# A change to a kernel

A Trainium2 kernel in raw Bass. Each change is traced through the code before it is run; then its result is given, and at the end why.

## The inputs

From the reference program:

~~~python
D_MODEL = 1024
BATCH = 1
SEQ = 1024
DEPTH = 2
N_A_LAYERS = DEPTH // 2
N_B_LAYERS = DEPTH - N_A_LAYERS
HG_HEADS = 8
HG_DK = 128
HG_DV = D_MODEL // HG_HEADS
HG_KEY_WIDTH = HG_HEADS * HG_DK
HG_VAL_WIDTH = HG_HEADS * HG_DV
HG_CHUNK = 64
SWA_Q_HEADS = 16
SWA_KV_HEADS = 4
SWA_GROUP = SWA_Q_HEADS // SWA_KV_HEADS
SWA_HEAD_DIM = 64
SWA_WIDTH = SWA_Q_HEADS * SWA_HEAD_DIM
SWA_KV_WIDTH = SWA_KV_HEADS * SWA_HEAD_DIM
WINDOW = 128
SWA_BLOCK = WINDOW
MEM_TOKENS = 256
MEM_HEADS = 4
MEM_HEAD_DIM = 128
MEM_WIDTH = MEM_HEADS * MEM_HEAD_DIM
ROPE_THETA = 10000.0
NORM_EPS = 1e-6
A_IN_SPLITS = (HG_KEY_WIDTH, HG_KEY_WIDTH, HG_VAL_WIDTH, HG_VAL_WIDTH, MEM_WIDTH, MEM_WIDTH)
B_IN_SPLITS = (SWA_WIDTH, SWA_WIDTH, MEM_WIDTH, MEM_WIDTH)
A_IN_WIDTH = sum(A_IN_SPLITS)
B_IN_WIDTH = sum(B_IN_SPLITS)
A_OUT_WIDTH = HG_VAL_WIDTH + MEM_WIDTH
B_OUT_WIDTH = SWA_WIDTH + MEM_WIDTH
kernel_name = "yoco_hgrn2_swa_sink_memory_trunk"
_drawn_inputs = setup_inputs
def setup_inputs(seed: int = 0) -> dict:
    key = jax.random.key(seed)
    ks = jax.random.split(key, 20)
    def nrm(k, shape, scale):
        return jax.random.normal(k, shape, jnp.float32) * scale
    x = nrm(ks[0], (BATCH, SEQ, D_MODEL), 1.0)
    mem = nrm(ks[1], (BATCH, MEM_TOKENS, D_MODEL), 1.0)
    offsets = jax.random.randint(ks[2], (BATCH, 1), 0, 4096, dtype=jnp.int32)
    positions = offsets + jnp.arange(SEQ, dtype=jnp.int32)[None, :]
    return {
        "x": x,
        "mem": mem,
        "positions": positions,
        "pre_norm_g": 1.0 + nrm(ks[3], (DEPTH, D_MODEL), 0.02),
        "post_norm_g": 1.0 + nrm(ks[4], (DEPTH, D_MODEL), 0.02),
        "mem_norm_g": 1.0 + nrm(ks[5], (DEPTH, D_MODEL), 0.02),
        "w_mem_kv": nrm(ks[6], (DEPTH, D_MODEL, 2 * MEM_WIDTH), D_MODEL ** -0.5),
        "a_w_in": nrm(ks[7], (N_A_LAYERS, D_MODEL, A_IN_WIDTH), D_MODEL ** -0.5),
        "a_lb_logits": nrm(ks[8], (N_A_LAYERS + 1, HG_KEY_WIDTH), 0.5),
        "a_out_norm_g": 1.0 + nrm(ks[9], (N_A_LAYERS, HG_VAL_WIDTH), 0.02),
        "a_w_out": nrm(ks[10], (N_A_LAYERS, A_OUT_WIDTH, D_MODEL), A_OUT_WIDTH ** -0.5),
        "kv_norm_g": 1.0 + nrm(ks[11], (D_MODEL,), 0.02),
        "w_kv_shared": nrm(ks[12], (D_MODEL, 2 * SWA_KV_WIDTH), D_MODEL ** -0.5),
        "b_w_in": nrm(ks[13], (N_B_LAYERS, D_MODEL, B_IN_WIDTH), D_MODEL ** -0.5),
        "b_sinks": nrm(ks[14], (N_B_LAYERS, SWA_Q_HEADS), 0.5),
        "b_w_out": nrm(ks[15], (N_B_LAYERS, B_OUT_WIDTH, D_MODEL), B_OUT_WIDTH ** -0.5),
    }
def setup_inputs(seed=0):
    import zlib
    import numpy as np
    out = dict(_drawn_inputs(seed))
    spreads = {}
    factors = {'mem_norm_g': 7.435, 'a_out_norm_g': 10.677, 'kv_norm_g': 17.197, 'b_sinks': 48.527}
    for name, (base, spread) in spreads.items():
        noise = np.random.default_rng([zlib.crc32(name.encode()), seed]).standard_normal(out[name].shape)
        drawn = base * np.exp(spread * noise) if base else spread * noise
        out[name] = __import__('jax').numpy.asarray(drawn.astype(out[name].dtype))
    for name, factor in factors.items():
        out[name] = (out[name] * factor).astype(out[name].dtype)
    return out
~~~

## The kernel

This version passes the check below. Parts that the changes do not touch are left out, as marked.

~~~python
from contextlib import ExitStack
import numpy as np
import concourse.bass as bass
from concourse import mybir
F32 = mybir.dt.float32
F32R = mybir.dt.float32r
I32 = mybir.dt.int32
U8 = mybir.dt.uint8
ACT = mybir.ActivationFunctionType
ALU = mybir.AluOpType
AX = mybir.AxisListType
P = 128
D = 1024
T = 1024
KB = D // P
HALF = 512
HEADS = 8
CH = T // P
LEVELS = 7
MT = 256
MH = 4
EB = 12
GROUPS = 4
DH = 64
# ... lines 25 to 31 left out
N_AM = N_H + 4 * HEADS
N_AO = N_AM + 4 * MH
N_K = N_AO + KB
# ... lines 35 to 40 stand in the diff
        self.n = base + 4 * stage + i
        self.before = base // 2 + 2 * stage + i // 2
# ... lines 43 to 45 left out
def build(nc, x, mem, positions, pre_g, post_g, mem_g, w_mem, a_w_in, lb_logits, out_g, a_w_out, kv_g,
          w_kv, b_w_in, sinks, b_w_out, c_ident, c_level, c_window, c_freq, h_dram, k_dram, out):
    ctx = ExitStack()
    with ctx:
# ... lines 50 to 60 left out
        X = sb("X", [P, 16, T], F32R)
# ... lines 62 to 73 left out
        out_col = sb("out_col", [P, HEADS])
        lb2 = sb("lb2", [P, 2, HEADS])
        lb = sb("lb", [P, HEADS])
        oml = sb("oml", [P, HEADS])
        lbt = sb("lbt", [P, 2, HEADS])
        freq = sb("freq", [P, 1])
        sink_b = sb("sink_b", [P, 4 * GROUPS])
        eps_c = sb("eps_c", [P, 1])
        ST = sb("ST", [P, 2, P])
        EL = sb("EL", [P, CH])
# ... lines 84 to 99 left out
        PT = ar("PT", 9, [P, T])
# ... lines 101 to 104 left out
        RB0 = PT
# ... lines 106 to 122 left out
        OLO = ar("OLO", 0, [P, 8, T], F32R)
# ... lines 124 to 128 left out
        VALL = ar("VALL", 4, [P, CH, 2 * P])
        VG = ar("VG", 6, [P, CH, DH])
# ... lines 131 to 144 left out
        SC = psum("SC", [P, 2, HALF])
        OB = psum("OB", [P, HALF])
        MB = psum("MB", [P, HALF])
        SCF = SC[:, :, :].rearrange("p a t -> p (a t)")
# ... lines 149 to 163 left out
        s_rb0 = sem("s_rb0")
# ... lines 165 to 194 left out
        s_rnl = sem("s_rnl")
        s_rn = sem("s_rn")
        s_on = sem("s_on")
# ... lines 198 to 251 left out
        s_vg = sem("s_vg")
# ... lines 253 to 273 left out
        def _(sp):
            for dst, src in (
# ... lines 276 to 278 left out
                (sink_b[:, :], sinks[0:1, :].to_broadcast([P, 4 * GROUPS])),
# ... lines 280 to 283 left out
            def load(t, src, rows=KB):
                wait(sp, s_wlo, t.n - 1)
                sp.dma_start(w_raw[:, t.slot, 0:rows, :], src).then_inc(s_w_in[t.slot], 16)
            def part(w, at):
                return w[bass.ds(at, 1)].rearrange("a p k c -> (a p) k c")
            def load_head(h):
                for i, which in enumerate((0, 3, 1, 2)):
                    load(Tile(N_H, h, i), part(a_w_in, which * KB + h))
            load_head(0)
            with sp.Fori(1, HEADS) as h:
                load_head(h)
            def load_mem(base, layer, m):
                w, at = (a_w_in, 4 * KB) if layer == 0 else (b_w_in, 2 * KB)
                load(Tile(base, m, 0), part(w, at + MH + m))
                load(Tile(base, m, 1), part(w, at + m))
                load(Tile(base, m, 2), part(w_mem, layer * 2 * MH + m))
                load(Tile(base, m, 3), part(w_mem, layer * 2 * MH + MH + m))
# ... lines 301 to 306 left out
            with sp.Fori(0, MH) as m:
# ... lines 308 to 311 left out
            with sp.Fori(0, GROUPS) as g:
# ... lines 313 to 315 left out
            with sp.Fori(0, MH) as m:
# ... lines 317 to 319 left out
        def _(pe):
            def x_hi(e, half):
                return X[:, e, half * HALF:(half + 1) * HALF]
            def x_lo(e, half):
                return X[:, 8 + e, half * HALF:(half + 1) * HALF]
# ... lines 325 to 333 stand in the diff
                    wh, wl = w_hi[:, t.slot, e, :], w_lo[:, t.slot, e, :]
                    for a, (w, act) in enumerate(((wh, hi), (wh, lo), (wl, hi))):
                        for half in range(2):
                            mm = nc.tensor.matmul(Z[:, t.slot, half * HALF:(half + 1) * HALF], w, act(e, half),
# ... lines 338 to 347 stand in the diff
                    for a, (w, act) in enumerate(((w_hi, MHI), (w_hi, MLO), (w_lo, MHI))):
# ... lines 349 to 351 left out
                for u in between:
# ... lines 353 to 361 left out
            def hgrn_units(r):
                def v_turn(part):
                    def unit():
# ... lines 365 to 372 left out
                    return unit
                def diagonal(part):
# ... lines 375 to 380 stand in the diff
                                                  q_of(r)[:, at:at + P], start=True, stop=True)
                        mm.then_inc(s_diag, 1)
                    return unit
                def level(l):
                    def unit():
                        pe.wait_ge(s_hat, LEVELS * r + l + 1)
                        if l < 2:
                            pe.wait_ge(s_diag_ev, 2 * r + l + 1)
                        else:
                            pe.wait_ge(s_pred, LEVELS * r + l - 1)
                        for c in range(CH):
                            mm = nc.tensor.matmul(SC[:, l % 2, c * 64:(c + 1) * 64], KH[:, l % 2, c * P:(c + 1) * P],
                                                  QH[:, l % 2, c * 64:(c + 1) * 64], start=True, stop=True)
                        mm.then_inc(s_lev, 1)
                    return unit
                def kd_turn(part):
                    def unit():
# ... lines 398 to 406 left out
                    return unit
                def chunk(c):
                    def unit():
# ... lines 410 to 419 left out
                        if c > 0:
                            pe.wait_ge(s_st, (CH - 1) * r + c)
# ... lines 422 to 425 left out
                        if c < CH - 1:
                            nc.tensor.matmul(MB[:, 0:P], KDT[:, c * P:(c + 1) * P], VN[:, c * P:(c + 1) * P],
                                             start=True, stop=True).then_inc(s_stm, 1)
                    return unit
                def norm(part):
                    def unit():
                        pe.wait_ge(s_osq, 2 * r + part + 1)
                        nc.tensor.matmul(SC[:, part, :], ones[:, :], SQ[:, :], start=True, stop=True).then_inc(s_oss, 1)
# ... lines 434 to 443 stand in the diff
            def head_stage(h, units):
                tq, tg, tf, tv = (Tile(N_H, h, i) for i in range(4))
                first = isinstance(h, int) and h == 0
                if not first:
                    pe.wait_ge(s_sg, 10 * h - 3)
                tile(tq, units[0], ready=(lambda e: pe.wait_ge(s_xlo, e + 1)) if first else None)
                if not first:
                    pe.wait_ge(s_tv, h)
                tile(tg, units[1])
                pe.wait_ge(s_silu, 2 * h + 1)
# ... lines 454 to 465 stand in the diff
                    nc.tensor.matmul(MB[:, 0:MT], ones[:, :], MSQ[:, e % 2, :], start=(e == 0), stop=(e == KB - 1))\
                      .then_inc(s_mss, 1)
            def mem_units(layer, m):
                r = MH * layer + m
                def v_turn():
# ... lines 471 to 474 left out
                def scores(j):
                    def unit():
                        if j == 0:
                            pe.wait_ge(s_km, r + 1)
                            pe.wait_ge(s_mq, r + 1)
                        if j >= 2:
                            pe.wait_ge(s_mexp, 4 * r + j - 1)
                        for a in range(2):
                            at = (2 * j + a) * P
                            mm = nc.tensor.matmul(SC[:, j % 2, a * MT:(a + 1) * MT], MQ[:, at:at + P], KM[:, :],
                                                  start=True, stop=True)
                        mm.then_inc(s_msc, 1)
                    return unit
                def turn(j):
                    def unit():
# ... lines 490 to 499 left out
                    return unit
                def values(half):
                    def unit():
                        pe.wait_ge(s_mpt, 4 * r + 2 * half + 2)
                        if half == 1:
                            pe.wait_ge(s_mo, 2 * r + 1)
                        for b in range(2):
                            mm = nc.tensor.matmul(OB[:, :], VM[:, b, :], PTM[:, b, half * HALF:(half + 1) * HALF],
                                                  start=(b == 0), stop=(b == 1))
# ... lines 509 to 515 stand in the diff
                first = isinstance(m, int) and m == 0
                if not first:
                    pe.wait_ge(s_km, r)
                tile(tg, units[0])
                if not first:
                    pe.wait_ge(s_tvm, r)
                tile(tq, units[1])
# ... lines 523 to 525 left out
                mem_tile(tk)
                pe.wait_ge(s_mq, r + 1)
# ... lines 528 to 539 stand in the diff
                    if not (isinstance(s, int) and s == 0 and i < 2):
                        pe.wait_ge(s_y, KB * layer + 4 * s + i - 1)
                    tile(t, rows=EB, lo=o_lo, ready=ready)
                def split(e):
                    pe.wait_ge(s_olo, EB * layer + e + 1)
                r = MH * (layer + 1)
# ... lines 546 to 570 left out
            tile(Tile(N_K, 0, 0), ready=lambda e: pe.wait_ge(s_xlo, KB + e + 1))
# ... lines 572 to 586 left out
            def swa_units(r):
                def scores(b):
                    def unit():
# ... lines 590 to 596 stand in the diff
                            lo = P if b == 0 else 0
                            sc = SC[:, p, :].rearrange("q (h k) -> q h k", h=2)
                            mm = nc.tensor.matmul(sc[:, :, lo:2 * P], QR[:, p, b * P:(b + 1) * P],
                                                  KP[:, :, (b - 1) * P + lo:(b + 1) * P], start=True, stop=True)
                            mm.then_inc(s_sc, 1)
                    return unit
                def turn(b, k):
                    def unit():
                        pe.wait_ge(s_spn, CH * r + b + 1)
                        if b:
                            pe.wait_ge(s_spt, 15 * r + 2 * b - 1 + k)
                        for h in range(4):
                            mm = nc.tensor.transpose(MB[:, h * P:(h + 1) * P],
                                                     SM[:, b % 2, (2 * h + k) * P:(2 * h + k + 1) * P], ident[:, :])
                        mm.then_inc(s_spT, 1)
                    return unit
# ... lines 613 to 619 stand in the diff
                            for k in blocks:
                                heads = PTS[:, k, odd:4:2, :]
                                mm = nc.tensor.matmul(OB[odd * DH:(odd + 1) * DH, 0:2 * P],
# ... lines 623 to 637 stand in the diff
                tile(tiles[0], units[0])
                pe.wait_ge(s_rot, 2 + 2 * g) if not (isinstance(g, int) and g == 0) else pe.wait_ge(s_tvs, 2)
                tile(tiles[1], units[1])
# ... lines 641 to 653 stand in the diff
        def _(act):
            A = nc.scalar.activation
            def w_high(t, scaled=None, rows=slice(0, KB), extra=False):
# ... lines 657 to 660 left out
                A(w_hi[:, t.slot, rows, :], w_raw[:, t.slot, rows, :], ACT.Copy).then_inc(s_whi_x if extra else s_whi, 1)
            def sigmoid(z, tmp, steps, at, clamped, clamp_at):
                A(tmp, z, ACT.Exp, scale=-1.0).then_inc(steps, 1)
                act.wait_ge(clamped, clamp_at)
                A(tmp, tmp, ACT.Ln, bias=1.0).then_inc(steps, 1)
                act.wait_ge(steps, at + 2)
                A(tmp, tmp, ACT.Exp, scale=-1.0).then_inc(steps, 1)
# ... lines 668 to 674 left out
            A(lbt[:, :, :], lb2[:, :, :], ACT.Exp).then_inc(s_lb, 1)
# ... lines 676 to 683 stand in the diff
                A(X[:, e, :], XS[:, e % 2, :], ACT.Copy).then_inc(s_xhi, 1)
            def hgrn_steps(r):
# ... lines 686 to 691 left out
                def level(l):
                    half = 1 << l
                    e = E2[:, l % 2, :].rearrange("p (n f i) -> p n f i", f=2, i=half)
                    act.wait_ge(s_dif, 8 * r + l + 1)
                    A(e[:, :, 0, :], e[:, :, 0, :], ACT.Exp, scale=-1.0)
                    A(e[:, :, 1, :], e[:, :, 1, :], ACT.Exp).then_inc(s_dec, 1)
                def q_decay():
                    act.wait_ge(s_hat, LEVELS * r + 6)
                    A(E2[:, 1, :], CUM[:, :], ACT.Exp).then_inc(s_dec, 1)
                    A(EL[:, :], CUM[:, P - 1:T:P], ACT.Exp).then_inc(s_el, 1)
# ... lines 702 to 712 left out
                def inverse(part):
                    act.wait_ge(s_oss, 2 * r + part + 1)
# ... lines 715 to 736 stand in the diff
                    sigmoid(Z[:, 0, :], T1, s_sg, 10 * h, s_clamp, 3 * h + 1)
                if attend:
# ... lines 739 to 752 stand in the diff
                    square(0)
                if project:
# ... lines 755 to 757 left out
                    A(T1, Z[:, 0, :], ACT.Exp, scale=-1.0).then_inc(s_sg, 1)
                    act.wait_ge(s_clamp, 3 * h + 3)
                    A(T2, T1, ACT.Ln, bias=1.0).then_inc(s_sg, 1)
                    act.wait_ge(s_sg, 10 * h + 8)
                    A(T2, T2, ACT.Exp, scale=-1.0).then_inc(s_sg, 1)
                    act.wait_ge(s_k, h + 1)
                    A(T2, T2, ACT.Ln, scale=oml[:, bass.ds(h, 1)], bias=lb[:, bass.ds(h, 1)]).then_inc(s_sg, 1)
                if attend:
# ... lines 766 to 770 left out
            head_stage(0, True, False)
            with act.Fori(1, HEADS) as h:
                head_stage(h, True, True)
            head_stage(HEADS, False, True)
            def mem_prepare(layer):
# ... lines 776 to 781 left out
                A(RBM[:, :], MB[:, 0:MT], ACT.Ln, scale=1.0 / D, bias=eps_c[:, :]).then_inc(s_rbm, 1)
                act.wait_ge(s_rbm, 2 * layer + 1)
                A(RBM[:, :], RBM[:, :], ACT.Exp, scale=-0.5).then_inc(s_rbm, 1)
# ... lines 785 to 787 left out
            def mem_attend(layer, m):
                r = MH * layer + m
# ... lines 790 to 792 left out
                def exps(j):
                    act.wait_ge(s_mneg, 4 * r + j + 1)
                    for a in range(2):
                        e = A(MP[:, j % 2, a, :], SC[:, j % 2, a * MT:(a + 1) * MT], ACT.Exp, scale=MEM_SCALE,
                              bias=sm_neg[:, j % 2, a:a + 1], accum_out=sm_den[:, j % 2, a:a + 1])
                    e.then_inc(s_mexp, 1)
                def p_copy(j):
                    act.wait_ge(s_mpT, 4 * r + j + 1)
                    A(PTM[:, :, j * 2 * P:(j + 1) * 2 * P], MB[:, :], ACT.Copy).then_inc(s_mpt, 1)
                return v_copy, exps, p_copy
            def mem_stage(base, layer, m, project, attend, gain, last=False):
                r = MH * layer + m
                if attend:
                    v_copy, exps, p_copy = mem_attend(layer, m - 1)
                    act.wait_ge(s_mm, Tile(base, m, 0).n)
                    A(TVM[:, :], Z[:, 1, 0:MT], ACT.Copy).then_inc(s_tvm, 1)
                if project:
                    w_high(Tile(base, m, 1), 20 + 2 * m + 2 if gain else None)
                if attend:
                    v_copy()
                    exps(0)
                    exps(1)
                    p_copy(0)
                    exps(2)
                    p_copy(1)
                    exps(3)
                    p_copy(2)
                if project:
# ... lines 821 to 824 left out
                if attend:
                    p_copy(3)
                if project:
# ... lines 828 to 836 left out
            def mem_phase(base, layer):
                mem_prepare(layer)
                gain = layer == 1
                mem_stage(base, layer, 0, True, False, gain)
                with act.Fori(1, MH - gain) as m:
                    mem_stage(base, layer, m, True, True, gain)
                if gain:
                    mem_stage(base, layer, MH - 1, True, True, gain, last=True)
                mem_stage(base, layer, MH, False, True, gain)
            def out_phase(base, layer):
                w_high(Tile(base, 0, 0), rows=slice(KB, EB), extra=True)
                for e in range(EB):
                    if e == 0:
                        wait(act, s_mm, base)
                        if layer == 0:
                            act.wait_ge(s_on, 2 * HEADS)
                        else:
                            act.wait_ge(s_so, CH * GROUPS)
                    if e == KB:
                        act.wait_ge(s_mo, 2 * MH * (layer + 1))
                    A(X[:, e, :], O[:, e, :], ACT.Copy).then_inc(s_ohi, 1)
                def one(s, i, last=False):
                    t = Tile(base, s, i)
                    j = 4 * s + i
                    if not last:
                        w_high(Tile(base, s, i + 1) if i < 3 else Tile(base, s + 1, 0), rows=slice(0, EB))
# ... lines 863 to 866 left out
                    A(O[:, j, :], Z[:, i % 2, :], ACT.Copy, scale=post_col[:, layer, j:j + 1]).then_inc(s_y, 1)
# ... lines 868 to 873 left out
                A(RB[:, :], SCF, ACT.Ln, scale=1.0 / D, bias=eps_c[:, :])\
                    .then_inc(s_rbl, 1)
                act.wait_ge(s_rbl, layer + 1)
                A(RB[:, :], RB[:, :], ACT.Exp, scale=-0.5).then_inc(s_rb, 1)
# ... lines 878 to 885 left out
            A(RB[:, :], SCF, ACT.Ln, scale=1.0 / D, bias=eps_c[:, :])\
                .then_inc(s_rb2l, 1)
            act.wait_ge(s_rb2l, 1)
            A(RB[:, :], RB[:, :], ACT.Exp, scale=-0.5).then_inc(s_rb2, 1)
# ... lines 890 to 910 left out
            def swa_attend(r):
                def exps(b):
                    lo = P if b == 0 else 0
                    sm = SM[:, b % 2, :].rearrange("p (h k) -> p h k", h=4)
                    act.wait_ge(s_sneg, CH * r + b + 1)
                    for h in range(4):
                        A(sm[:, h, lo:], sm[:, h, lo:], ACT.Exp, scale=SWA_SCALE, bias=sm_neg[:, b % 2, h:h + 1],
                          accum_out=sm_den[:, b % 2, h:h + 1])
                    A(sm_snk[:, b % 2, :], sm_snk[:, b % 2, :], ACT.Exp).then_inc(s_sexp, 1)
                def p_copy(b, k):
                    act.wait_ge(s_spT, 15 * r + (2 * b + k if b else 1))
                    if b:
                        act.wait_ge(s_spv, CH * r + b)
                    A(PTS[:, k, :, :], MB[:, :], ACT.Copy).then_inc(s_spt, 1)
                return exps, p_copy
            def swa_stage(g, project, attend):
# ... lines 927 to 940 stand in the diff
                    sigmoid(Z[:, i, :], T1, s_ssg, 6 * g + 3 * i, s_sclamp, 2 * g + i + 1)
                scaled = 4 + 4 * g
# ... lines 943 to 961 stand in the diff
                        act.wait_ge(s_spv, CH * g)
                    A(VG[:, :, :], VALL[:, :, bass.ds(g * DH, DH)], ACT.Copy).then_inc(s_vg, 1)
            swa_stage(0, True, False)
            with act.Fori(1, GROUPS) as g:
                swa_stage(g, True, True)
            swa_stage(GROUPS, False, True)
# ... lines 968 to 970 left out
        def _(dve):
# ... lines 972 to 974 left out
            def w_low(t, rows=slice(0, KB), extra=False):
                dve.wait_ge(s_whi_x if extra else s_whi, (1 + (t.n > N_AO)) if extra else t.n + 1)
                TT(w_lo[:, t.slot, rows, :], w_raw[:, t.slot, rows, :], w_hi[:, t.slot, rows, :].bitcast(F32),
                   ALU.subtract).then_inc(s_wlo_x if extra else s_wlo, 1)
            nc.vector.memset(ones[:, :], 1.0).then_inc(s_memset, 1)
            nc.vector.memset(eps_c[:, :], EPS).then_inc(s_memset, 1)
# ... lines 981 to 989 left out
            dve.wait_ge(s_lbd, 3)
# ... lines 991 to 997 stand in the diff
                dve.wait_ge(s_xhi, e + 1)
                dve.wait_ge(s_xs, e + 1)
                TT(X[:, 8 + e, :], XS[:, e % 2, :], X[:, e, :].bitcast(F32), ALU.subtract).then_inc(s_xlo, 1)
            def clamp(tmp, steps, at, sem_):
                dve.wait_ge(steps, at)
                TS(tmp, tmp, BIG, None, ALU.min).then_inc(sem_, 1)
            def hgrn_steps(r):
                def dif(l):
                    half = 1 << l
                    e = E2[:, l % 2, :].rearrange("p (n b) -> p n b", b=2 * half)
                    c = CUM[:, :].rearrange("p (n b) -> p n b", b=2 * half)
                    if l == 0:
                        dve.wait_ge(s_cum, r + 1)
                    if l >= 2:
                        dve.wait_ge(s_hat, LEVELS * r + l - 1)
                    TT(e, c, c[:, :, half - 1:half].to_broadcast([P, T // (2 * half), 2 * half]), ALU.subtract)\
                        .then_inc(s_dif, 1)
                def dif_end():
                    dve.wait_ge(s_hat, LEVELS * r + LEVELS)
                    c = CUM[:, :].rearrange("p (n b) -> p n b", b=P)
                    TT(E2[:, 0, :].rearrange("p (n b) -> p n b", b=P), c[:, :, P - 1:P].to_broadcast([P, CH, P]), c,
                       ALU.subtract).then_inc(s_dif, 1)
# ... lines 1020 to 1036 left out
                def state(c):
                    dve.wait_ge(s_stm, (CH - 1) * r + c + 1)
                    st = MB[:, 0:P]
                    if c == 0:
                        i = nc.vector.tensor_copy(ST[:, 1, :], st)
                    else:
                        dve.wait_ge(s_el, r + 1)
                        dve.wait_ge(s_st, (CH - 1) * r + c)
                        i = STT(ST[:, (c + 1) % 2, :], ST[:, c % 2, :], EL[:, c:c + 1], st, ALU.mult, ALU.add)
                    i.then_inc(s_st, 1)
                def gate(part):
                    o = O[:, bass.ds(r, 1), part * HALF:(part + 1) * HALF]
                    dve.wait_ge(s_osq, 2 * r + part + 1)
                    STT(o, OB[:, :].unsqueeze(1), out_col[:, bass.ds(r, 1)], o, ALU.mult, ALU.mult).then_inc(s_og, 1)
                return dif, dif_end, diagonal, merge, state, gate
# ... lines 1052 to 1059 stand in the diff
                    diagonal(0)
                    diagonal(1)
                    dif(2)
                    merge(0)
                    dif(3)
                    merge(1)
                if project:
# ... lines 1067 to 1070 left out
                if attend:
                    dif(4)
                    merge(2)
                    dif(5)
# ... lines 1075 to 1080 stand in the diff
                    dve.wait_ge(s_sg, 10 * h + 6)
# ... lines 1082 to 1106 stand in the diff
                head_stage(h, True, True)
            head_stage(HEADS, False, True)
# ... lines 1109 to 1118 left out
            def mem_attend(layer, m):
                r = MH * layer + m
# ... lines 1121 to 1126 left out
                def normalise(j):
                    dve.wait_ge(s_mexp, 4 * r + j + 1)
                    nc.vector.reciprocal(sm_inv[:, j % 2, 0:2], sm_den[:, j % 2, 0:2]).then_inc(s_minv, 1)
                    dve.wait_ge(s_minv, 4 * r + j + 1)
                    for a in range(2):
                        i = TS(MP[:, j % 2, a, :], MP[:, j % 2, a, :], sm_inv[:, j % 2, a:a + 1], None, ALU.mult)
                    i.then_inc(s_mpn, 1)
                def gate(half):
                    dve.wait_ge(s_mpv, 2 * r + half + 1)
                    o = O[:, bass.ds(m + 8, 1), half * HALF:(half + 1) * HALF]
                    TT(o, OB[:, :].unsqueeze(1), o, ALU.mult).then_inc(s_mo, 1)
                return maximum, normalise, gate
            def mem_stage(base, layer, m, project, attend):
                r = MH * layer + m
                if attend:
                    maximum, normalise, gate = mem_attend(layer, m - 1)
                    maximum(0)
                if project:
                    w_low(Tile(base, m, 1))
                if attend:
                    maximum(1)
                    normalise(0)
                    maximum(2)
                    normalise(1)
                    maximum(3)
                    normalise(2)
                if project:
# ... lines 1154 to 1157 left out
                if attend:
                    normalise(3)
                    gate(0)
                    gate(1)
                if project:
# ... lines 1163 to 1192 left out
            def mem_phase(base, layer):
                mem_prepare(layer)
                mem_stage(base, layer, 0, True, False)
                with dve.Fori(1, MH) as m:
                    mem_stage(base, layer, m, True, True)
                mem_stage(base, layer, MH, False, True)
            def out_phase(base, layer):
                w_low(Tile(base, 0, 0), rows=slice(KB, EB), extra=True)
                for e in range(EB):
                    dve.wait_ge(s_ohi, EB * layer + e + 1)
                    lo = X[:, 12 + e, :] if e < 4 else OLO[:, e - 4, :]
                    TT(lo, O[:, e, :], X[:, e, :].bitcast(F32), ALU.subtract).then_inc(s_olo, 1)
                for j in range(1, KB):
                    w_low(Tile(base, j // 4, j % 4), rows=slice(0, EB))
# ... lines 1207 to 1237 left out
            def swa_attend(r):
                def mask(b):
                    lo = P if b == 0 else 0
# ... lines 1241 to 1243 left out
                    for p in range(2):
                        dve.wait_ge(s_sc, 16 * r + 2 * b + p + 1)
                        TT(sm[:, 2 * p:2 * p + 2, lo:], SC[:, p, :].rearrange("p (h k) -> p h k", h=2)[:, :, lo:],
                           bc(window[:, lo:], 2), ALU.add).then_inc(s_msk, 1)
                    dve.wait_ge(s_msk, 16 * r + 2 * b + 2)
                    nc.vector.tensor_reduce(sm_max[:, b % 2, :], sm[:, :, lo:], AX.X, ALU.max).then_inc(s_smax, 1)
                    dve.wait_ge(s_smax, CH * r + b + 1)
                    sink = sink_b[:, bass.ds(4 * r, 4)]
                    STT(sm_max[:, b % 2, :], sm_max[:, b % 2, :], SWA_SCALE, sink, ALU.mult, ALU.max).then_inc(s_sm, 1)
                    dve.wait_ge(s_sm, 2 * (CH * r + b) + 1)
                    TT(sm_snk[:, b % 2, :], sink, sm_max[:, b % 2, :], ALU.subtract).then_inc(s_sm, 1)
                    TS(sm_neg[:, b % 2, :], sm_max[:, b % 2, :], -1.0, None, ALU.mult).then_inc(s_sneg, 1)
                def normalise(b):
                    lo = P if b == 0 else 0
                    sm = SM[:, b % 2, :].rearrange("p (h k) -> p h k", h=4)
                    dve.wait_ge(s_sexp, CH * r + b + 1)
                    TT(sm_den[:, b % 2, :], sm_den[:, b % 2, :], sm_snk[:, b % 2, :], ALU.add).then_inc(s_sden, 1)
                    dve.wait_ge(s_sden, CH * r + b + 1)
                    nc.vector.reciprocal(sm_inv[:, b % 2, :], sm_den[:, b % 2, :]).then_inc(s_sinv, 1)
                    dve.wait_ge(s_sinv, CH * r + b + 1)
                    for h in range(4):
                        i = TS(sm[:, h, lo:], sm[:, h, lo:], sm_inv[:, b % 2, h:h + 1], None, ALU.mult)
                    i.then_inc(s_spn, 1)
                def gate(b):
                    dve.wait_ge(s_spv, CH * r + b + 1)
                    o = O[:, bass.ds(2 * r, 2), b * P:(b + 1) * P]
                    TT(o, OB[:, 0:2 * P].rearrange("p (a t) -> p a t", a=2), o,
                       ALU.mult).then_inc(s_so, 1)
                return mask, normalise, gate
# ... lines 1273 to 1286 stand in the diff
                    TT(O[:, bass.ds(2 * g + i, 1), :], Z[:, i:i + 1, :], T1.unsqueeze(1), ALU.mult).then_inc(s_sgate, 1)
                if attend:
                    dve.wait_ge(s_mm, Tile(N_S, g, 0).n)
                    rotate(1, 2 + 2 * (g - 1) + 1, QR[:, 1, :], RA)
# ... lines 1291 to 1311 stand in the diff
            swa_stage(GROUPS, False, True)
# ... lines 1313 to 1315 left out
        def _(pool):
# ... lines 1317 to 1346 left out
            with pool.Fori(1, HEADS) as r:
                hgrn(r)
            def load_memory(layer):
                if layer == 0:
                    pool.wait_ge(s_on, 2 * HEADS)
                else:
                    pool.wait_ge(s_so, CH * GROUPS)
# ... lines 1354 to 1375 left out
            def scale(t, col):
# ... lines 1377 to 1379 left out
            scale(Tile(N_K, 0, 0), kv_col[:, :])
            pool.dma_start(RTP[:, :], positions.to_broadcast([P, T])).then_inc(s_pos, 16)
            for i in range(1, 4):
                scale(Tile(N_K, 0, i), kv_col[:, :])
            scale(Tile(N_S, 0, 0), pre_col[:, 1, :])
# ... lines 1385 to 1393 left out
            def swa(g, first=False):
                for i in range(1, 4):
                    scale(Tile(N_S, g, i), pre_col[:, 1, :])
                scale(Tile(N_S, g + 1, 0), pre_col[:, 1, :])
# ... lines 1398 to 1423 left out
def constants():
    ident = np.eye(P, dtype=np.float32)
    s = np.arange(P)[:, None]
    level = np.zeros((P, LEVELS, CH, P // 2), np.float32)
# ... lines 1428 to 1459 left out
def kernel(**inputs):
# ... lines 1461 to 1464 left out
    for name, a in _layout({n: np.asarray(a) for n, a in inputs.items()}) + list(constants().items()):
        a = np.ascontiguousarray(a)
        arrays[f"in_{name}"] = a
        args.append(nc.dram_tensor(f"in_{name}", a.shape, mybir.dt.from_np(a.dtype), kind="ExternalInput").ap())
    args.append(nc.dram_tensor("h_scratch", (P, KB, T), F32, kind="Internal").ap())
    args.append(nc.dram_tensor("k_scratch", (GROUPS, 2, DH // 2, T), F32, kind="Internal").ap())
    args.append(nc.dram_tensor("out_0", (P, KB, T), F32, kind="ExternalOutput").ap())
# ... lines 1472 to 1474 left out
~~~

## The check

Each version is built for the chip and then run in the instruction-level simulator with its race detector on. The run must end, and the outputs must be finite and agree with the reference within bounds. A version can fail by a data race, a semaphore race, a deadlock, NaN or inf, wrong values, a read of memory that it has not written, or a refusal by the build. The simulator fills memory that was never written with NaN and refuses most reads of bytes that still belong to an earlier tile.

## Change 1, to the kernel above

~~~diff
--- before.py
+++ after.py
@@ -35,6 +35,7 @@
 N_S = N_K + 4
 N_BM = N_S + 4 * GROUPS
 N_BO = N_BM + 4 * MH
+SWA_ROUNDS = (4, 7, 10, 13, 16, 19, 22, 25, 28, 30)
 class Tile:
     def __init__(self, base, stage, i):
         self.slot = i % 2
@@ -325,9 +326,8 @@
             def o_lo(e, half):
                 row = X[:, 12 + e, :] if e < 4 else OLO[:, e - 4, :]
                 return row[:, half * HALF:(half + 1) * HALF]
-            def tile(t, between=(), rows=KB, hi=x_hi, lo=x_lo, ready=None):
+            def tile(t, between=None, rows=KB, hi=x_hi, lo=x_lo, ready=None):
                 wait(pe, s_wlo, t.n + 1)
-                units, done = list(between), 0
                 for e in range(rows):
                     if ready:
                         ready(e)
@@ -338,10 +338,8 @@
                                                   start=(e == 0 and a == 0), stop=(e == rows - 1 and a == 2))
                     if e == rows - 1:
                         mm.then_inc(s_mm, 1)
-                    until = len(units) * (e + 1) // rows
-                    for u in units[done:until]:
+                    for u in (between or {}).get(e, ()):
                         u()
-                    done = until
             def mem_tile(t, between=()):
                 wait(pe, s_wlo, t.n + 1)
                 for e in range(KB):
@@ -375,6 +373,8 @@
                     def unit():
                         pe.wait_ge(s_k, r + 1)
                         pe.wait_ge(s_silu, 2 * r + 1)
+                        if part == 1:
+                            pe.wait_ge(s_rnl, 2 * r + 1)
                         for c in range(4):
                             at = (4 * part + c) * P
                             mm = nc.tensor.matmul(SC[:, part, c * P:(c + 1) * P], KK[:, at:at + P],
@@ -434,10 +434,10 @@
                     return unit
                 v, d, l, kd, c, n = v_turn, diagonal, level, kd_turn, chunk, norm
                 return (
-                    [v(0), d(0), v(1), d(1), l(0), l(1)],
-                    [l(2), l(3), l(4), l(5)],
-                    [l(6), kd(0), kd(1), c(0), c(1), c(2), c(3)],
-                    [c(4), n(0), c(5), c(6), c(7), n(1)],
+                    {0: [d(0)], 1: [d(1)], 3: [v(0)], 4: [l(0)], 5: [v(1)], 6: [l(1)], 7: [l(2)]},
+                    {1: [l(3)], 3: [l(4)], 5: [l(5)], 7: [l(6)]},
+                    {0: [kd(0)], 1: [kd(1)], 2: [c(0)], 3: [c(1)], 4: [c(2)], 5: [c(3)], 7: [c(4), n(0)]},
+                    {1: [c(5)], 3: [c(6)], 4: [c(7)], 7: [n(1)]},
                 )
             def q_of(r):
                 return Q[:, r % 2, :] if isinstance(r, int) else Q[:, bass.ds(r % 2, 1), :].rearrange("p a t -> p (a t)")
@@ -454,12 +454,15 @@
                 tile(tf, units[2])
                 pe.wait_ge(s_silu, 2 * h + 2)
                 tile(tv, units[3])
-            head_stage(0, ((), (), (), ()))
+            def alone(steps):
+                for step in steps:
+                    for e in sorted(step):
+                        for u in step[e]:
+                            u()
+            head_stage(0, (None,) * 4)
             with pe.Fori(1, HEADS) as h:
                 head_stage(h, hgrn_units(h - 1))
-            for step in hgrn_units(HEADS - 1):
-                for u in step:
-                    u()
+            alone(hgrn_units(HEADS - 1))
             def mem_prepare(layer):
                 for e in range(KB):
                     pe.wait_ge(s_msq, KB * layer + e + 1)
@@ -509,7 +512,8 @@
                         mm.then_inc(s_mpv, 1)
                     return unit
                 s, t, v = scores, turn, values
-                return [v_turn, s(0), s(1), t(0), s(2), t(1), s(3), t(2)], [v(0), t(3), v(1)]
+                return ({0: [v_turn], 1: [s(0)], 2: [s(1)], 4: [t(0)], 5: [s(2)], 6: [t(1)], 7: [s(3)]},
+                        {1: [t(2)], 3: [v(0), t(3)], 5: [v(1)]})
             def mem_stage(base, layer, m, units):
                 r = MH * layer + m
                 tg, tq, tk, tv = (Tile(base, m, i) for i in range(4))
@@ -528,12 +532,10 @@
                 mem_tile(tv)
             def mem_phase(base, layer):
                 mem_prepare(layer)
-                mem_stage(base, layer, 0, ((), ()))
+                mem_stage(base, layer, 0, (None, None))
                 with pe.Fori(1, MH) as m:
                     mem_stage(base, layer, m, mem_units(layer, m - 1))
-                for step in mem_units(layer, MH - 1):
-                    for u in step:
-                        u()
+                alone(mem_units(layer, MH - 1))
             def out_phase(base, layer):
                 def one(s, i, ready=None):
                     t = Tile(base, s, i)
@@ -590,7 +592,6 @@
                         if b == 0:
                             pe.wait_ge(s_kp, 16 * 4 * (r + 1))
                             pe.wait_ge(s_rot, 2 + 2 * r + 2)
-                            pe.wait_ge(s_vg, r + 1)
                         for p in range(2):
                             if b:
                                 pe.wait_ge(s_msk, 16 * r + 2 * b + p - 1)
@@ -613,7 +614,9 @@
                 def values(b):
                     def unit():
                         pe.wait_ge(s_spt, 15 * r + 2 * b + 1)
-                        if b:
+                        if b == 0:
+                            pe.wait_ge(s_vg, r + 1)
+                        else:
                             pe.wait_ge(s_so, CH * r + b)
                         blocks = (1,) if b == 0 else (0, 1)
                         for odd in range(2):
@@ -623,15 +626,20 @@
                                                       VG[:, b - 1 + k, :], heads, start=(k == blocks[0]), stop=(k == 1))
                         mm.then_inc(s_spv, 1)
                     return unit
-                units = [scores(0)]
-                for b in range(CH):
-                    if b < CH - 1:
-                        units.append(scores(b + 1))
-                    if b:
-                        units.append(turn(b, 0))
-                    units.append(turn(b, 1))
-                    units.append(values(b))
-                return units[:10], units[10:20], units[20:]
+                steps = [{}, {}, {}, {}]
+                def put(k, unit):
+                    steps[k // KB].setdefault(k % KB, []).append(unit)
+                for i, k in enumerate(SWA_ROUNDS):
+                    b = i - 2
+                    if b > 0:
+                        put(k, turn(b, 0))
+                    if b >= 0:
+                        put(k + 1, turn(b, 1))
+                    if i < CH:
+                        put(k + 1, scores(i))
+                    if b >= 0:
+                        put(min(k + 2, 4 * KB - 1), values(b))
+                return steps
             def swa_stage(g, units):
                 tiles = [Tile(N_S, g, i) for i in range(4)]
                 pe.wait_ge(s_rot, 2 + 2 * g - 1) if not (isinstance(g, int) and g == 0) else pe.wait_ge(s_tvs, 1)
@@ -641,13 +649,11 @@
                 pe.wait_ge(s_sgate, 2 * g + 1)
                 tile(tiles[2], units[2])
                 pe.wait_ge(s_sgate, 2 * g + 2)
-                tile(tiles[3])
-            swa_stage(0, ((), (), ()))
+                tile(tiles[3], units[3])
+            swa_stage(0, (None,) * 4)
             with pe.Fori(1, GROUPS) as g:
                 swa_stage(g, swa_units(g - 1))
-            for step in swa_units(GROUPS - 1):
-                for u in step:
-                    u()
+            alone(swa_units(GROUPS - 1))
             mem_phase(N_BM, 1)
             out_phase(N_BO, 1)
         @block.scalar
@@ -676,8 +682,8 @@
             w_high(Tile(N_H, 0, 0))
             act.wait_ge(s_xss, KB)
             act.wait_ge(s_memset, 2)
-            A(RB0[:, :], SCF, ACT.Ln, scale=1.0 / D, bias=eps_c[:, :]).then_inc(s_rb0, 1)
-            act.wait_ge(s_rb0, 1)
+            A(RB0[:, :], SCF, ACT.Ln, scale=1.0 / D, bias=eps_c[:, :]).then_inc(s_rnl, 1)
+            act.wait_ge(s_rnl, 1)
             A(RB0[:, :], RB0[:, :], ACT.Exp, scale=-0.5).then_inc(s_rb0, 1)
             for e in range(KB):
                 act.wait_ge(s_xs, e + 1)
@@ -715,22 +721,22 @@
                     if part:
                         act.wait_ge(s_on, 2 * r + 1)
                     A(RN[:, :], SC[:, part, :], ACT.Ln, scale=1.0 / P, bias=eps_c[:, :]).then_inc(s_rnl, 1)
-                    act.wait_ge(s_rnl, 2 * r + part + 1)
+                    act.wait_ge(s_rnl, 2 * r + part + 2)
                     A(RN[:, :], RN[:, :], ACT.Exp, scale=-0.5).then_inc(s_rn, 1)
                 return v_out, v_copy, level, q_decay, k_decay, kd_copy, square, inverse
             def head_stage(h, project, attend):
                 tiles = [Tile(N_H, h, i) for i in range(5)]
                 if attend:
                     v_out, v_copy, level, q_decay, k_decay, kd_copy, square, inverse = hgrn_steps(h - 1)
+                    level(0)
                     v_out()
                 if project:
                     w_high(tiles[1])
                 if attend:
-                    level(0)
+                    level(1)
                     v_copy(0)
-                    level(1)
+                    level(2)
                     v_copy(1)
-                    level(2)
                 if project:
                     w_high(tiles[2])
                     act.wait_ge(s_mm, 4 * h + 1)
@@ -739,14 +745,14 @@
                     level(3)
                     level(4)
                     level(5)
+                    level(6)
+                    q_decay()
                 if project:
                     w_high(tiles[3])
                     act.wait_ge(s_mm, 4 * h + 2)
                     act.wait_ge(s_silu, 2 * h + 1)
                     sigmoid(Z[:, 1, :], T1, s_sg, 10 * h + 3, s_clamp, 3 * h + 2)
                 if attend:
-                    level(6)
-                    q_decay()
                     k_decay()
                     kd_copy(0)
                     kd_copy(1)
@@ -927,14 +933,15 @@
                 tiles = [Tile(N_S, g, i) for i in range(4)]
                 if attend:
                     exps, p_copy = swa_attend(g - 1)
-                def blocks(b0, b1):
-                    for b in range(b0, b1):
-                        if b < CH:
-                            exps(b)
-                        if b:
-                            if b > 1:
-                                p_copy(b - 1, 0)
-                            p_copy(b - 1, 1)
+                def rounds(i0, i1):
+                    for i in range(i0, i1):
+                        b = i - 2
+                        if b > 0:
+                            p_copy(b, 0)
+                        if b >= 0:
+                            p_copy(b, 1)
+                        if i < CH:
+                            exps(i)
                 def gate(i):
                     act.wait_ge(s_mm, tiles[i].n + 1)
                     wait(act, s_sgate, 2 * g + i)
@@ -943,19 +950,22 @@
                 if project:
                     w_high(tiles[1], scaled + 2)
                 if attend:
-                    blocks(0, 4)
+                    rounds(0, 1)
                 if project:
                     w_high(tiles[2], scaled + 3)
                     gate(0)
                 if attend:
-                    blocks(4, 6)
+                    rounds(1, 4)
                 if project:
                     w_high(tiles[3], scaled + 4)
                     gate(1)
                 if attend:
-                    blocks(6, 9)
+                    rounds(4, CH)
                 if project:
                     w_high(Tile(N_S, g + 1, 0), scaled + 5)
+                if attend:
+                    rounds(CH, CH + 2)
+                if project:
                     if isinstance(g, int) and g == 0:
                         act.wait_ge(s_vs, 4)
                     else:
@@ -991,7 +1001,7 @@
             TT(oml[:, :], lb[:, :], lbt[:, 1, :], ALU.mult).then_inc(s_lb, 1)
             TT(lb[:, :], lb[:, :], lbt[:, 0, :], ALU.mult).then_inc(s_lb, 1)
             w_low(Tile(N_H, 0, 0))
-            dve.wait_ge(s_rb0, 2)
+            dve.wait_ge(s_rb0, 1)
             for e in range(KB):
                 STT(XS[:, e % 2, :], O[:, e, :], pre_col[:, 0, e:e + 1], RB0[:, :], ALU.mult, ALU.mult)\
                     .then_inc(s_xs, 1)
@@ -1052,8 +1062,6 @@
             def head_stage(h, project, attend):
                 if attend:
                     dif, dif_end, diagonal, merge, state, gate = hgrn_steps(h - 1)
-                    dif(0)
-                    dif(1)
                 if project:
                     w_low(Tile(N_H, h, 1))
                 if attend:
@@ -1075,6 +1083,7 @@
                     merge(3)
                     dif(6)
                     merge(4)
+                    dif_end()
                 if project:
                     w_low(Tile(N_H, h, 3))
                     clamp(T1, s_sg, 10 * h + 4, s_clamp)
@@ -1082,25 +1091,34 @@
                     TT(O[:, bass.ds(h, 1), :], Z[:, 1:2, :], T1.unsqueeze(1), ALU.mult).then_inc(s_silu, 1)
                 if attend:
                     merge(5)
-                    dif_end()
                     merge(6)
-                    for c in range(3):
+                    for c in range(4):
                         state(c)
                     gate(0)
                 if project:
                     w_low(Tile(N_H, h + 1, 0))
+                if attend:
+                    state(4)
+                if project:
                     clamp(T1, s_sg, 10 * h + 7, s_clamp)
+                if attend:
+                    state(5)
+                if project:
                     dve.wait_ge(s_sg, 10 * h + 9)
                     dve.wait_ge(s_clamp, 3 * h + 3)
                     STT(KK[:, :], T1, oml[:, bass.ds(h, 1)], T2, ALU.mult, ALU.mult).then_inc(s_k, 1)
+                if attend:
+                    state(6)
+                if project:
                     dve.wait_ge(s_sg, 10 * h + 10)
                     for c in range(CH):
                         i = nc.vector.tensor_tensor_scan(CUM[:, c * P:(c + 1) * P], ones[:, :], T2[:, c * P:(c + 1) * P],
                                                          0.0, ALU.mult, ALU.add)
                     i.then_inc(s_cum, 1)
-                if attend:
-                    for c in range(3, CH - 1):
-                        state(c)
+                    next_dif = hgrn_steps(h)[0]
+                    next_dif(0)
+                    next_dif(1)
+                if attend:
                     gate(1)
             head_stage(0, True, False)
             with dve.Fori(1, HEADS) as h:
@@ -1273,14 +1291,14 @@
             def swa_stage(g, project, attend):
                 if attend:
                     mask, normalise, gate = swa_attend(g - 1)
-                def blocks(b0, b1):
-                    for b in range(b0, b1):
-                        if b < CH:
-                            mask(b)
-                        if 1 <= b <= CH:
-                            normalise(b - 1)
-                        if b >= 2:
-                            gate(b - 2)
+                def rounds(i0, i1):
+                    for i in range(i0, i1):
+                        if 1 <= i <= CH:
+                            normalise(i - 1)
+                        if i < CH:
+                            mask(i)
+                        if i >= 2:
+                            gate(i - 2)
                 def silu(i):
                     clamp(T1, s_ssg, 6 * g + 3 * i + 1, s_sclamp)
                     dve.wait_ge(s_ssg, 6 * g + 3 * i + 3)
@@ -1291,21 +1309,23 @@
                 if project:
                     w_low(Tile(N_S, g, 1))
                 if attend:
-                    blocks(0, 4)
+                    rounds(0, 1)
                 if project:
                     w_low(Tile(N_S, g, 2))
                     silu(0)
                 if attend:
-                    blocks(4, 7)
+                    rounds(1, 4)
                 if project:
                     w_low(Tile(N_S, g, 3))
                     silu(1)
                 if attend:
-                    blocks(7, 10)
+                    rounds(4, CH)
                 if project:
                     w_low(Tile(N_S, g + 1, 0))
                     dve.wait_ge(s_mm, Tile(N_S, g, 2).n + 1)
                     rotate(0, 2 + 2 * g, QR[:, 0, :], RA)
+                if attend:
+                    rounds(CH, CH + 2)
             swa_stage(0, True, False)
             with dve.Fori(1, GROUPS) as g:
                 swa_stage(g, True, True)
~~~

### Trace

1. Hunks in order.
- `SWA_ROUNDS`, ten numbers.
- `tile` takes a dict e -> units.
- `diagonal(1)` gains a wait on `s_rnl`.
- The HGRN units move (SC, MB, OB).
- `alone` drains the last head, memory head and group.
- The memory units become two dicts.
- `scores(0)` loses its `s_vg` wait and `values(0)` gains it (VG).
- The SWA units spread over four tiles.
- RB0's Ln increments `s_rnl`; `s_rb0` ends at 1.
- ACT reorders the levels, `q_decay` (E2, EL) and the SWA rounds.
- DVE moves `dif`, `dif_end`, `state` and the SWA rounds, and issues the next head's `dif(0)`, `dif(1)` early (E2).

2. Types. `(between or {}).get(e, ())` accepts None or a dict. Stages 0 pass `(None,) * 4` or `(None, None)`. `hgrn_units` returns four dicts, `mem_units` two, `swa_units` a list of four. `alone` walks each in key order, the same order the loop stages use. `mem_tile` keeps its own list form and gets no dict in any printed call.

3. `s_rnl` counts. RB0's Ln gives 1. Head r then gives 2r+2 and 2r+3, and ACT waits for `2 * r + part + 2`, which matches. `diagonal(1)` of head r waits for 2r+1: the RB0 read at r=0, `inverse(1)` of head r-1 otherwise. All increments are by ACT with a wait after each. DVE's `s_rb0 >= 1` now means the Exp, the only increment left on it. Closed.

4. Can `diagonal(0)` overwrite SC bank 0 while `inverse(0)` of head r-1 reads it? `v_turn(0)` no longer precedes it. PE has passed `norm(1)` of r-1, by the printed pattern fed by `square(1)`. If ACT issues `inverse(0)` first, its Ln is complete, since ACT waits on `s_rnl` before the Exp. The ACT lines placing `inverse(0)` and `square(1)` (766 to 770) are left out, so that order is not shown. Nothing printed contradicts it.

5. Early `dif`. Each head gives eight `s_dif`: dif(0) to dif(6), then `dif_end` at 8r+8. In stage h DVE issues `dif_end` of h-1, then `next_dif(0)` and `next_dif(1)`, making 8h+1 and 8h+2, as `level(0)` and `level(1)` expect. `dif(0)` waits on `s_cum >= h+1`, just incremented. Stage 7 prepares head 7 for stage 8.

6. Does the early write of E2 hit a reader of head h-1? Its last readers are the product made from `q_decay` (slot 1) and the `kd_turn` transposes (slot 0). DVE has passed `state(6)`, hence `s_stm` of `chunk(6)`, which follows both `kd_turn` units on PE, and the chunks take the decayed q. So these readers precede it. The Pool text is left out; the chain rests on what PE consumes. `gate(1)` does not use E2. CUM's rewrite follows `s_sg 10h+10`, an ACT step after `q_decay`.

7. Deadlock in the HGRN levels? Tile 0 runs d0, d1, v0, l0, v1, l1, l2. `l(2)` needs level(2), which ACT issues after `v_copy(0)`; `v(0)` precedes it on PE. Tile 1 runs l3, l4, l5, l6. DVE's `dif_end` now precedes `w_low` of tile 3 and needs `s_hat 7r+7`. That needs ACT's level(6), issued before `w_high(tiles[3])`, and the KH/QH slot freed by l(4) at e=3. l(4) needs `s_pred 7r+3`, which `merge(2)` gives. Neither needs tile 3. l(6) needs `s_pred 7r+5`, `merge(4)`, before `dif_end`. Open chain, no cycle.

8. Chunks. `chunk(4)` sits in tile 2 at e=7 after the `s_mm` increment and waits for `s_st 7r+4`. DVE runs state 0 to 3 before `gate(0)`, so the count arrives. `gate(0)` needs `square(0)`, which follows chunk 3. Its OB reuse wait is in left-out lines; the order c4 then n0 is as before. `state(4)` needs c(4); `state(5)` needs c(5), tile 3 e=1, whose w_low is done. `s_k` follows `state(5)`, and ACT's last Ln needs `s_k`; c(5) does not need that Ln. `state(6)` needs c(6), which needs state(5). c(7) needs state(6). n(1) needs `square(1)`, after the Ln. `gate(1)` comes last. No cycle.

9. Memory heads. `t(2)` moves from tile 0 into tile 1 at e=1, while ACT's `p_copy(2)` stands before its next `w_high`. Can tile 1 start? It needs `w_low(Tile(base, m, 1))`, issued after `maximum(0)`, with its `w_high` earlier still, and `s_tvm r`, ACT's first step. Yes. `normalise(2)` needs `exps(2)`, before `p_copy(1)`. Closed.

10. SWA positions. i=0: s0 at 5. i=1: s1 at 8. i=2: turn(0,1), s2 at 11, v0 at 12. i=3: 13, 14, s3 at 14, v1 at 15. i=7: t5 at 25 and 26, s7 at 26, v5 at 27. i=8: 28, 29, v6 at 30. i=9: turn(7,0) at 30 behind v6, turn(7,1) and v7 at 31. All 8 scores, 15 turns and 8 values appear once, in index order, so `15 * r` still fits.

11. Round cycle. Turn b needs `normalise(b)`, DVE round b+1, itself needing `exps(b)` of ACT round b. `mask(i)` needs s(i), behind turn(i-2,1), which needs normalise(i-2). `p_copy(b,0)` needs `s_spv 8r+b`, v(b-1), before turn(b,0). v(b) needs `gate(b-1)`, in round b+1, after mask(b+1), whose scores come earlier on PE. No cycle.

12. Against the tiles. `silu(0)` needs tile 0 only. ACT rounds 1 to 3 and DVE rounds 1 to 3 need at most step 15, in tile 1. Then `w_high`/`w_low` of tile 3 and `silu(1)` come, giving `s_sgate 2g+2` for tile 3. Rounds 4 to 7 reach step 27, inside tile 3, already released. `normalise(7)` follows `w_low(Tile(N_S, g + 1, 0))` and `rotate(0)`, which need tile 2 only. Pool scales (g+1, 0) before its left-out lines, so a KP reload that waits for score 7 need not block these weights.

13. QR and SM. `rotate(0)` overwrites `QR[:, 0, :]` while s7 now lies in tile 3. It follows `mask(7)`, whose `s_sc 16r+16` means s7 is complete. `mask(2)` overwrites SM slot 0 read by turn(0,1); that turn is before s2 on PE, matmuls complete in order, and mask waits on `s_sc` before writing. For slot 1, turn(1,1) precedes s3 likewise. `sm_den` and `sm_snk` of slot b%2: `mask(b)` follows `normalise(b-1)`, which waited on exps(b-1), and normalise(b-2).

14. VG. Only `values` reads it. ACT rewrites it after `s_spv >= CH * g`, reached at step 31 by work ACT and DVE have already queued: ACT's copy stands after `rounds(CH, CH + 2)`. `values(0)` waits `s_vg r+1`, so the read is ordered. `p_copy(0,1)` on PTS follows that wait on ACT. MB for turn(0,1) was released by v7's wait on `s_spt`. `values(0)` takes OB after `gate(7)`: DVE issued it before `normalise(0)`, and v0 lies behind that normalise.

15. Weighing. Counts, unit order and tile boundaries all agree, and no cycle was found. The riskiest new access is the early `next_dif` write of E2, closed by `state(6)`'s wait `dve.wait_ge(s_stm, (CH - 1) * r + c + 1)`. The remaining doubt is `diagonal(0)` on SC bank 0, which rests on the left-out order of `inverse(0)`. The forecast is a pass.

Verdict before the run: it passes the check (chance of passing: 80 in 100).

### Result

The version passed the check.

## Why change 1 passed

A near version failed with a data race:

~~~text
PsumBankConflict: PSUM bank conflict (core 0): PE WRITE(SC) and the earlier Activation READ(SC) both use PSUM bank 5, partitions 0-31, and nothing orders them: the earlier instruction is Activation instruction #75 and engine PE is only synchronized with Activation instructions through #74.
Prior Instruction I-4735 : ACT Activation wait:S[s_on]>=R[Activation_tmp_4603] out=[dt.float32@RN_87_set:[[512, 128], [1, 512]]] in=[dt.float32@SC_set+512:[[1024, 128], [1, 512]], dt.float32@eps_c_69_set:[[1, 128], [1, 1]], 0.0078125, 0] func=ActivationFunctionType.Ln  update:S[s_rnl]++1
[cut]
~~~

From that version to this one:

~~~diff
--- before.py
+++ after.py
@@ -374,4 +374,6 @@
                         pe.wait_ge(s_k, r + 1)
                         pe.wait_ge(s_silu, 2 * r + 1)
+                        if part == 1:
+                            pe.wait_ge(s_rnl, 2 * r + 1)
                         for c in range(4):
                             at = (4 * part + c) * P
@@ -681,6 +683,6 @@
             act.wait_ge(s_xss, KB)
             act.wait_ge(s_memset, 2)
-            A(RB0[:, :], SCF, ACT.Ln, scale=1.0 / D, bias=eps_c[:, :]).then_inc(s_rb0, 1)
-            act.wait_ge(s_rb0, 1)
+            A(RB0[:, :], SCF, ACT.Ln, scale=1.0 / D, bias=eps_c[:, :]).then_inc(s_rnl, 1)
+            act.wait_ge(s_rnl, 1)
             A(RB0[:, :], RB0[:, :], ACT.Exp, scale=-0.5).then_inc(s_rb0, 1)
             for e in range(KB):
@@ -720,5 +722,5 @@
                         act.wait_ge(s_on, 2 * r + 1)
                     A(RN[:, :], SC[:, part, :], ACT.Ln, scale=1.0 / P, bias=eps_c[:, :]).then_inc(s_rnl, 1)
-                    act.wait_ge(s_rnl, 2 * r + part + 1)
+                    act.wait_ge(s_rnl, 2 * r + part + 2)
                     A(RN[:, :], RN[:, :], ACT.Exp, scale=-0.5).then_inc(s_rn, 1)
                 return v_out, v_copy, level, q_decay, k_decay, kd_copy, square, inverse
@@ -959,7 +961,10 @@
                     gate(1)
                 if attend:
-                    rounds(4, CH + 2)
+                    rounds(4, CH)
                 if project:
                     w_high(Tile(N_S, g + 1, 0), scaled + 5)
+                if attend:
+                    rounds(CH, CH + 2)
+                if project:
                     if isinstance(g, int) and g == 0:
                         act.wait_ge(s_vs, 4)
@@ -997,5 +1002,5 @@
             TT(lb[:, :], lb[:, :], lbt[:, 0, :], ALU.mult).then_inc(s_lb, 1)
             w_low(Tile(N_H, 0, 0))
-            dve.wait_ge(s_rb0, 2)
+            dve.wait_ge(s_rb0, 1)
             for e in range(KB):
                 STT(XS[:, e % 2, :], O[:, e, :], pre_col[:, 0, e:e + 1], RB0[:, :], ALU.mult, ALU.mult)\
~~~

The place most likely to break is `diagonal(1)`. It writes `SC[:, 1, ...]`, the half that the previous head's `inverse(1)` reads in its Ln. Change 1 puts `d(0)` and `d(1)` ahead of `v(0)` and `v(1)`. The old order likely reached PE through ACT work issued after that Ln; those wait lines are left out.

The near version lacked `pe.wait_ge(s_rnl, 2 * r + 1)`. Its message names a PE write of SC and ACT's Ln on `SC_set+512` with update `s_rnl`, in bank 5. PE was synchronized with ACT only through #74, while the Ln is #75.

RB0's Ln now gives `s_rnl` its first count. Head r-1's `inverse(1)` then brings it to 2(r-1)+3 = 2r+1, exactly the value awaited. For r=0 the value 1 comes from RB0's Ln. ACT's own wait becomes `2 * r + part + 2`, and `s_rb0` keeps only the Exp, hence `dve.wait_ge(s_rb0, 1)`.

The deciding rule is in the message and in the Trainium skill's PSUM page: TensorE and ScalarE may not touch one bank and quadrant at once, so the Ln must finish before the write. The chip was not run.

The diff also splits ACT's `rounds(4, CH + 2)`, which has nothing to do with this message. By the printed orders the near version would also have deadlocked there: ACT's `p_copy(7, 0)` needs `normalise(7)`, which DVE issues after `w_low(Tile(N_S, g + 1, 0))`, and that needs the `w_high` which ACT issued only after the rounds.

The trace in hindsight. Step 3 decided it: its counts, 2r+2 and 2r+3 for head r and 2r+1 for `diagonal(1)`, recount correctly. It named the RB0 read and `inverse(1)` as what the wait covers, though not the SC bank that the wait protects. Step 15 ranked the early E2 write as riskiest instead.

Step 12 is too narrow where it says that `w_low(Tile(N_S, g + 1, 0))` needs tile 2 only: its `w_high` stands behind ACT's `rounds(4, CH)`, whose `p_copy(5, 1)` needs the turn at step 26, in tile 3. Tile 3 is already released, so its conclusion stands.

Steps 4, 6, 7, 8, 9 and 12 rest partly on left-out lines: the `inverse` and `square` order, the decay products, `merge`, the chunk waits, the memory-stage `w_high` and Pool's reloads. The pass settles step 4's doubt about `diagonal(0)` and step 6's about E2 for the simulator only.

To carry over. When units on one engine are reordered, check for each PSUM bank that the unit now first still waits, directly or through a chain, for the last other-engine read of that bank from the previous trip. If a semaphore gains an earlier increment, recount every wait on it, first trip included.
